# A change to a kernel

A Trainium2 kernel in raw Bass for eight cores. Each change is traced through the code before it is run; then its result is given, and at the end why.

## The inputs

From the reference program:

~~~python
D_MODEL = 1024
BATCH = 32
SEQ = 2048
DEPTH = 4
MEM_LEN = 256
POOL_WIDTH = D_MODEL // 4
POOL_GROUPS = 4
POOL_WINDOWS = (2, 4, 8, 16)
HEAD_DIM = 64
ATTN_WIDTH = 3 * D_MODEL // 8
ATTN_HEADS = ATTN_WIDTH // HEAD_DIM
DILATED_PATTERNS = ((128, 1), (512, 4), (2048, 16))
ATTN_BLOCK = 128
LRU_WIDTH = 3 * D_MODEL // 8
LRU_BLOCKS = 6
LRU_CONV = 4
LRU_C = 8.0
MIX_WIDTH = POOL_WIDTH + ATTN_WIDTH + LRU_WIDTH
IN_WIDTH = POOL_WIDTH + 3 * ATTN_WIDTH + 2 * LRU_WIDTH
MEM_HEADS = 4
MEM_HEAD_DIM = D_MODEL // MEM_HEADS
D_FF = 2816
FFN_CONV = 3
EPS = 1e-6
def setup_inputs(seed: int = 0) -> dict:
    key = jax.random.key(seed)
    ks = jax.random.split(key, 32)
    L = DEPTH
    gw = POOL_WIDTH // POOL_GROUPS
    bw = LRU_WIDTH // LRU_BLOCKS
    def nrm(k, shape, scale):
        return jax.random.normal(k, shape, jnp.float32) * scale
    a0 = jax.random.uniform(ks[14], (L, LRU_WIDTH), jnp.float32, 0.9, 0.999)
    return {
        'x': nrm(ks[0], (BATCH, SEQ, D_MODEL), 1.0),
        'mem': nrm(ks[1], (BATCH, MEM_LEN, D_MODEL), 1.0),
        'norm_mix': 1.0 + nrm(ks[2], (L, D_MODEL), 0.1),
        'w_in': nrm(ks[3], (L, D_MODEL, IN_WIDTH), D_MODEL ** -0.5),
        'pool_w': nrm(ks[4], (L, POOL_GROUPS, gw, gw), gw ** -0.5),
        'pool_scale': 1.0 + nrm(ks[5], (L, POOL_WIDTH), 0.1),
        'q_gain': 1.0 + nrm(ks[6], (L, HEAD_DIM), 0.1),
        'k_gain': 1.0 + nrm(ks[7], (L, HEAD_DIM), 0.1),
        'lru_conv_w': nrm(ks[8], (L, LRU_CONV, LRU_WIDTH), LRU_CONV ** -0.5),
        'lru_conv_b': nrm(ks[9], (L, LRU_WIDTH), 0.02),
        'lru_wa': nrm(ks[10], (L, LRU_BLOCKS, bw, bw), bw ** -0.5),
        'lru_ba': nrm(ks[11], (L, LRU_WIDTH), 0.02),
        'lru_wx': nrm(ks[12], (L, LRU_BLOCKS, bw, bw), bw ** -0.5),
        'lru_bx': nrm(ks[13], (L, LRU_WIDTH), 0.02),
        'lru_lambda': jnp.log(a0) - jnp.log1p(-a0),
        'w_out': nrm(ks[15], (L, MIX_WIDTH, D_MODEL), MIX_WIDTH ** -0.5),
        'norm_mem': 1.0 + nrm(ks[16], (L, D_MODEL), 0.1),
        'norm_memkv': 1.0 + nrm(ks[17], (L, D_MODEL), 0.1),
        'w_q_mem': nrm(ks[18], (L, D_MODEL, D_MODEL), D_MODEL ** -0.5),
        'w_kv_mem': nrm(ks[19], (L, D_MODEL, 2 * D_MODEL), D_MODEL ** -0.5),
        'mq_gain': 1.0 + nrm(ks[20], (L, MEM_HEAD_DIM), 0.1),
        'mk_gain': 1.0 + nrm(ks[21], (L, MEM_HEAD_DIM), 0.1),
        'w_o_mem': nrm(ks[22], (L, D_MODEL, D_MODEL), D_MODEL ** -0.5),
        'norm_ffn': 1.0 + nrm(ks[23], (L, D_MODEL), 0.1),
        'w_up': nrm(ks[24], (L, D_MODEL, 2 * D_FF), D_MODEL ** -0.5),
        'ffn_conv_w': nrm(ks[25], (L, FFN_CONV, D_FF), FFN_CONV ** -0.5),
        'ffn_conv_b': nrm(ks[26], (L, D_FF), 0.02),
        'w_down': nrm(ks[27], (L, D_FF, D_MODEL), D_FF ** -0.5),
    }
~~~

## The kernel

This version passes the check below. Parts that the changes do not touch are left out, as marked.

~~~python
import bisect
from contextlib import ExitStack
import numpy as np
import concourse.bass as bass
import concourse.mybir as mybir
from concourse.bass_utils import run_bass_kernel_spmd
F32 = mybir.dt.float32
BF16 = mybir.dt.bfloat16
AF = mybir.ActivationFunctionType
ALU = mybir.AluOpType
D = 1024
SEQ = 2048
DEPTH = 4
NCORE = 8
MEM = 256
DFF = 2816
NJ = DFF // 128
HJ = NJ // 2
INW = 2176
EPS = 1e-6
TT = 512
NTT = SEQ // TT
PATTERNS = ((128, 1), (512, 4), (2048, 16))
NWF = 3
NWM = 3
# ... lines 26 to 31 stand in the diff
class _Op:
    __slots__ = ("eng", "fns", "deps", "sig", "semi", "val", "dma", "dsem", "dval", "idx", "prio", "cost", "tab", "kb",
                 "nwait", "succ", "t0", "stg", "ts")
class Prog:
    ENGS = ("pe", "act", "dve", "pool", "sp")
    LAT = {"pe": 0.22, "act": 0.16, "dve": 0.12, "pool": 0.2, "sp": 0.1}
    TABLE = 1.28
    def __init__(self, nc, es):
        self.nc = nc
        self.es = es
        self.ops = []
# ... lines 43 to 46 left out
        self.rank = 0
        self.stg = ''
# ... lines 49 to 51 left out
    def op(self, eng, fns, reads=(), writes=(), dma=None, cost=0.1, tab=None, kb=0):
        o = _Op()
        o.eng = eng
        o.fns = fns if isinstance(fns, list) else [fns]
        o.sig = False
        o.dma = dma
        o.idx = len(self.ops)
        o.prio = (self.rank, o.idx)
        o.cost = cost
        o.tab = tab
        o.kb = kb
        o.stg = self.stg
# ... lines 64 to 66 left out
        for k in reads:
            w = lastw.get(k)
            if w is not None:
                deps.add(w)
            if k[0] in ("M", "F"):
                deps.update(x for x in readers.get(k, ()) if x.eng != eng)
# ... lines 73 to 83 left out
        for k in reads:
# ... lines 85 to 87 left out
            else:
                rl.append(o)
        self.ops.append(o)
# ... lines 91 to 97 left out
    def pe(self, fns, r=(), w=()):
        fl = fns if isinstance(fns, list) else [fns]
        c = 0.0
        for f in fl:
            c += max(self._free(f[1][2]), 64) / 2400.0 + 0.004
        return self.op("pe", fl, r, w, cost=c)
    def act(self, fn, r=(), w=()):
        kw = fn[2]
        c = 0.165 + self._free(kw["out"]) / 1200.0
        for k in ("scale", "bias"):
            if not isinstance(kw.get(k, 0.0), (int, float)):
                c += 0.05
        f = kw["func"]
        tab = None
        if f in (AF.Gelu_apprx_tanh, AF.Tanh):
            tab = "G"
        elif f in (AF.Exp, AF.Ln):
            tab = "E"
        return self.op("act", fn, r, w, cost=c, tab=tab)
# ... lines 117 to 125 left out
            c = 0.15 + n / 960.0
        if m == "tensor_tensor" and o.dtype == BF16 and kw["in0"].dtype == BF16 and kw["in1"].dtype == BF16:
            c = 0.15 + n / 1900.0
        return self.op("dve", fn, r, w, cost=c)
    def pool(self, fn, r=(), w=()):
# ... lines 131 to 137 stand in the diff
            o.nwait = len(o.deps)
        for o in ops:
            for d in o.deps:
                d.succ.append(o)
        ready = {e: [] for e in self.ENGS}
# ... lines 143 to 153 left out
        def make_ready(o, t):
            o.t0 = t
            lst = aready[o.tab] if o.eng == "act" else ready[o.eng]
            bisect.insort(lst, (o.prio, o), key=lambda z: z[0])
        def pick_act(t):
            cur = table[0]
            best = None
            for tb in ((None, cur) if cur is not None else (None, "G", "E")):
# ... lines 162 to 164 left out
            if cur is not None:
                other = "E" if cur == "G" else "G"
# ... lines 167 to 178 left out
            aready[best[1].tab].pop(0)
# ... lines 180 to 211 left out
        while events:
            nt, _, kind, x = events.pop()
# ... lines 214 to 231 left out
        self.ops = order
    def emit(self):
# ... lines 234 to 239 left out
        cur = {}
        for o in self.ops:
            if o.dma is not None:
                ent = self.dma_sems.get(o.dma)
                if ent is None:
                    ent = [self._new_sem("d_" + o.dma), 0]
                    self.dma_sems[o.dma] = ent
# ... lines 247 to 267 left out
        def run(engname, e):
            waited = {}
            for o in per_eng[engname]:
                need = {}
                for d in o.deps:
                    if d.dma is not None:
                        j = bisect.bisect_left(dma_idx[d.dma], o.idx) - 1
                        sem, val = d.dsem, dma_hist[d.dma][j][1]
# ... lines 276 to 280 left out
                for key, (sem, val) in need.items():
                    if waited.get(key, 0) < val:
# ... lines 283 to 293 left out
        with nc.Block() as block:
            @block.tensor
            def _(e): run("pe", e)
            @block.scalar
            def _(e): run("act", e)
            @block.vector
            def _(e): run("dve", e)
            @block.gpsimd
            def _(e): run("pool", e)
            @block.sync
            def _(e): run("sp", e)
def _piece(W, rows, cols):
    blk = np.stack([np.concatenate([W[r:r + 128, c:c + 128] for c in cols], axis=1) for r in rows], axis=1)
    return blk.reshape(128, -1)
def weight_pieces_layer(inp, l):
# ... lines 309 to 318 left out
    rows = [640, 768, 896, 0, 128, 256, 384, 512]
# ... lines 320 to 333 left out
        for oc in range(8):
            out.append(("dn%d_%d" % (part, oc), HJ, 128, _piece(w_down, drows, [oc * 128])))
    return out
class SP:
# ... lines 338 to 345 left out
    PER_LAYER = n
# ... lines 347 to 376 left out
def const_tables():
    slopes = np.array([2.0 ** (-8.0 * (h + 1) / 6) for h in range(6)], np.float64)
    j = np.arange(128)[:, None].astype(np.float64); i = np.arange(128)[None, :].astype(np.float64)
    E = np.zeros((128, 18, 2, 128), np.float64)
    for p, (w, d) in enumerate(PATTERNS):
        for h in range(6):
            S = slopes[h] * d
# ... lines 384 to 391 left out
        for hh in range(2):
# ... lines 393 to 397 left out
def build_program(nseq=4, nlayers=DEPTH, piece_meta=None):
    nc = bass.Bass("TRN2", target_bir_lowering=False)
    per_layer_elems = sum(k * n for _, k, n in piece_meta)
# ... lines 401 to 408 left out
    hD = nc.dram_tensor("hD", [nseq, D, SEQ], F32, kind="Internal").ap()
    nfD = nc.dram_tensor("nfD", [2, NTT, 128, 8 * TT], BF16, kind="Internal").ap()
    es = ExitStack()
    with es:
        P = Prog(nc, es)
        sb = lambda name, shape, dt: es.enter_context(nc.sbuf_tensor(name, shape, dt))
        hn = sb("hn", [128, 8, SEQ], BF16)
        mix = sb("mix", [128, 8, SEQ], BF16)
        kv = sb("kv", [128, 2, SEQ], BF16)
        scr = sb("scr", [128, 12, TT], F32)
        smallb = sb("smallb", [128, 7, TT], BF16)
        rsb = sb("rsb", [128, 2, TT], F32)
        sqb = sb("sqb", [128, 4, TT], BF16)
        Eb = sb("Eb", [128, 18, 256], BF16)
        hnf = sb("hnf", [128, 2, 8, TT], BF16)
        ffa = sb("ffa", [128, HJ, 2 * TT], BF16)
# ... lines 425 to 428 left out
        spt = sb("spt", [128, DEPTH, SP.PER_LAYER], F32)
        bdt = sb("bdt", [128, 8, 128], BF16)
        cst = sb("cst", [128, 34], F32)
        der = sb("der", [128, 12], F32)
        tails = sb("tails", [128, NJ, 2], F32)
        onesd = sb("onesd", [128, 128], BF16)
        onesh = sb("onesh", [128, 128], BF16)
        ones = sb("ones", [128, 128], BF16)
        bones = sb("bones", [128, 128], BF16)
        ident = sb("ident", [128, 128], BF16)
        idf = scr[:, 11, 0:128]
        memn = smallb[:, 0:4, :].rearrange("p a b -> p (a b)").rearrange("p (c m) -> p c m", c=8)
# ... lines 441 to 449 stand in the diff
        psb_ = es.enter_context(nc.psum_tensor("psb", [128, TT], F32))
        psu = es.enter_context(nc.psum_tensor("psu", [128, TT], F32))
        psv = es.enter_context(nc.psum_tensor("psv", [128, TT], F32))
        mbank = [psM[:, 0, :], psM[:, 1, :], psa[:, :], psb_[:, :]]
        fbank = [psu[:, :], psv[:, :], psG[:, 0:TT], psG[:, TT:2 * TT]]
        FK = [("F", 2), ("F", 3), ("F", 0), ("F", 1)]
        st = {"m": 0, "wf": 0, "wm": 0, "sq": 0, "hc": 0, "t1": 0, "rs": 0}
# ... lines 457 to 460 left out
        def mb():
            i = nxt("m", 4)
            return mbank[i], ("M", i)
# ... lines 464 to 466 left out
        for i, (nm, kc, n) in enumerate(piece_meta):
            index[nm] = (o_, kc, n)
            o_ += kc * n
        def weight(ring, l, nm):
            off, kc, n = index[nm]
            off += l * per_layer_elems
            if ring == "wf":
                slot = nxt("wf", NWF)
                dst = wfs[:, slot, 0:kc * n]
            else:
                slot = nxt("wm", NWM)
                dst = wms[:, slot, 0:kc * n]
            key = (ring, slot)
            P.dma(_I("dma_start", out=dst, in_=wst[:, off:off + kc * n]), "%s%d" % (ring, slot), kc * n * 128 * 2 / 1000.0,
                  w=[key], q="pool")
            return dst.rearrange("p (k n) -> p k n", k=kc), key
        P.dma(_I("dma_start", out=spt[:].rearrange("p a b -> p (a b)"), in_=spd), "c0", 300, w=["spt"])
        P.dma(_I("dma_start", out=cst[:], in_=cstd), "c1", 20, w=["cst"])
        P.dma(_I("dma_start", out=Eb[:].rearrange("p a b -> p (a b)"), in_=Ed), "c2", 1200, w=["Eb"], q="pool")
        P.dve(_I("memset", ones[:], 1.0), w=["ones"])
        P.dve(_I("memset", onesd[:], 1.0 / D), w=["onesd"])
        P.dve(_I("memset", onesh[:], 1.0 / 256.0), w=["onesh"])
        P.dve(_I("memset", bones[:], 0.0), w=["bones"])
        P.dve(_I("memset", bones[0:64, 0:64], 1.0 / 64.0), w=["bones"])
        P.dve(_I("memset", bones[64:128, 64:128], 1.0 / 64.0), w=["bones"])
        P.pool(_I("memset", idf[:], 1.0), w=[("scr", 11)])
        P.pool(_I("affine_select", out=idf[:], in_=idf[:], pattern=[[-1, 128]], compare_op=ALU.is_equal,
                  fill=0.0, base=0, channel_multiplier=1), r=[("scr", 11)], w=[("scr", 11)])
        P.dve(_I("tensor_copy", out=ident[:], in_=idf[:]), r=[("scr", 11)], w=["ident"])
# ... lines 496 to 504 stand in the diff
            P.dve(_I("tensor_tensor", out=out, in0=a, in1=b, op=op), r=r, w=w)
        def stt(out, a, s, b, r, w, op0=ALU.mult, op1=ALU.mult):
            P.dve(_I("scalar_tensor_tensor", out=out, in0=a, scalar=s, in1=b, op0=op0, op1=op1), r=r, w=w)
        def ts_(out, a, s1, s2, op0, op1, r, w):
            if op1 is None:
# ... lines 510 to 512 left out
        def S(i): return scr[:, i, :]
        def SK(i): return ("scr", i)
        def rstd(ps, pk, N):
            slot = nxt("rs", 2)
            rs = rsb[:, slot, 0:N]
            act(rs, ps[:, 0:N], AF.Ln, [pk], [("rsb", slot)], bias=EPS)
            act(rs, rs, AF.Exp, [("rsb", slot)], [("rsb", slot)], scale=-0.5)
            return rs, ("rsb", slot)
        def sumsq(srcs, keys, wmat, wkey, N):
            ps, pk = mb()
            n = len(srcs)
            for i in range(n):
                q = nxt("sq", 4)
                sq = sqb[:, q, 0:N]
                act(sq, srcs[i], AF.Square, [keys[i]] if not isinstance(keys[i], list) else keys[i], [("sqb", q)])
# ... lines 528 to 536 stand in the diff
            P.dma(_I("dma_start", out=bdt[:].rearrange("p a b -> p (a b)"), in_=bdd[:, l * 1024:(l + 1) * 1024]), "bd", 262,
                  w=["bdt"], q="pool")
            act(der[:, 0:3], spc(l, "llam", 0, 3), AF.Exp, ["spt"], ["der"], scale=-1.0)
            act(der[:, 0:3], der[:, 0:3], AF.Ln, ["der"], ["der"], bias=1.0)
            ts_(der[:, 0:3], der[:, 0:3], -4.0, None, ALU.mult, None, ["der"], ["der"])
            ts_(der[:, 3:4], spc(l, "q_gain"), 0.125, None, ALU.mult, None, ["spt", "der"], ["der"])
            ts_(der[:, 4:6], spc(l, "mqg", 0, 2), 1.0 / 16.0, None, ALU.mult, None, ["spt", "der"], ["der"])
            ts_(der[:, 6:9], spc(l, "lba", 0, 3), 0.5, None, ALU.mult, None, ["spt", "der"], ["der"])
            ts_(der[:, 9:12], spc(l, "lbx", 0, 3), 0.5, None, ALU.mult, None, ["spt", "der"], ["der"])
        def norm1(s, l):
            src = hsrc(s, l)
            for tt in range(NTT):
                ts = slice(tt * TT, (tt + 1) * TT)
                sl = [(8 * tt + c) % 12 for c in range(8)]
                for c in range(8):
                    P.dma(_I("dma_start", out=S(sl[c]), in_=src[s, c * 128:(c + 1) * 128, ts]), "nx%d" % sl[c], 262,
                          r=[("hD", s, c, tt)], w=[SK(sl[c])])
                rs, rk = sumsq([S(i) for i in sl], [SK(i) for i in sl], onesd, "onesd", TT)
                for c in range(8):
                    stt(hn[:, c, ts], S(sl[c]), spc(l, "g_mix", c), rs, [SK(sl[c]), rk, "spt"], [("hn", c, tt)])
        def qkv_units(l, c):
            w = {}
            def unit(i, tt):
# ... lines 560 to 563 left out
                wp, wk = w["qk"] if i < 2 else w["v"]
                cb = i if i < 2 else 0
                ts = slice(tt * TT, (tt + 1) * TT)
                ps, pk = mb()
                mm_group(ps, pk, [wp[:, kc, cb * 128:(cb + 1) * 128] for kc in range(8)], [hn[:, kc, ts] for kc in range(8)],
                         [wk] + hnk(tt))
                if i == 2:
                    act(kv[:, 1, ts], ps, AF.Identity, [pk], [("kv", 1, tt)])
                    return
                rs, rk = sumsq([ps], [pk], bones, "bones", TT)
                if i == 0:
                    stt(mix[:, 5 + c, ts], ps, der[:, 3:4], rs, [pk, rk, "der"], [("mix", 5 + c, tt)])
                else:
                    stt(kv[:, 0, ts], ps, spc(l, "k_gain"), rs, [pk, rk, "spt"], [("kv", 0, tt)])
            return [lambda i=i, tt=tt: unit(i, tt) for i in range(3) for tt in range(NTT)]
        def stage_lru(l, fill):
# ... lines 580 to 582 left out
            def a_unit(n):
# ... lines 584 to 587 left out
                wp, wk = wps[j]
                ts = slice(tt * TT, (tt + 1) * TT)
# ... lines 590 to 604 left out
            def b_unit(n):
                j, tt = units[n]
                ts = slice(tt * TT, (tt + 1) * TT)
# ... lines 608 to 641 left out
        def stage_pool(l):
            wp, wk = weight("wm", l, "pool")
# ... lines 644 to 650 left out
            for c in range(2):
                for tt in range(NTT):
                    ts = slice(tt * TT, (tt + 1) * TT)
# ... lines 654 to 664 left out
                pl = mix[:, 3 + c, :]
                plk = [("mix", 3 + c, tt) for tt in range(NTT)]
                for (lo, hi, F, fk) in ((0, 64, sA, AK), (64, 128, sB, BK)):
                    stt(pl[lo:hi, 16:SEQ], F[lo:hi, 16:SEQ], cst[lo:hi, 32 + c:33 + c], u[lo:hi, 16:SEQ],
                        fk + UK + ["cst"], plk, op1=ALU.subtract)
                    tt_(F[lo:hi, 0:16], F[lo:hi, 0:16], cst[lo:hi, c * 16:(c + 1) * 16], ALU.mult, fk + ["cst"], fk)
                    tt_(pl[lo:hi, 0:16], F[lo:hi, 0:16], u[lo:hi, 0:16], ALU.subtract, fk + UK, plk)
                for tt in range(NTT):
                    ts = slice(tt * TT, (tt + 1) * TT)
                    ps, pk = mb()
                    mm_group(ps, pk, [bdt[:, c, :]], [mix[:, 3 + c, ts]], ["bdt", ("mix", 3 + c, tt)])
                    act(mix[:, 3 + c, ts], ps, AF.Identity, [pk, "spt"], [("mix", 3 + c, tt)], scale=spc(l, "pool_scale", c))
        def stage_attn(c, first):
            acc = scr[:, 0:8, :].rearrange("p (a b) c -> p a (b c)", a=2)
            vt = scr[:, 8:12, :].rearrange("p a b -> p (a b)").bitcast(BF16).rearrange("p (n h k) -> p n h k", n=16, h=2)
            def VK(n): return SK(8 + n // 4)
            if first:
                P.pool(_I("memset", vt[:, :, :, 64:128].rearrange("p n h k -> p (n h) k"), 1.0), w=[SK(i) for i in range(8, 12)])
            qa = [("mix", 5 + c, tt) for tt in range(NTT)]
            ka = [("kv", 0, tt) for tt in range(NTT)]
            va = [("kv", 1, tt) for tt in range(NTT)]
            qx = mix[:, 5 + c, :]
            kx = kv[:, 0, :]
            vx = kv[:, 1, :]
            for p, (w_, d) in enumerate(PATTERNS):
                nb = (SEQ // d) // 128
                tiles = [(r, kb) for r in range(d) for kb in range(nb)]
                def tok(n, cnt=128):
                    r, kb = tiles[n]
                    s0 = kb * 128 * d + r
                    return slice(s0, s0 + (cnt - 1) * d + 1, d)
                def vbatch(b):
                    ob = 2 + b % 2
                    P.pe([_I("matmul", mbank[ob][:, i * 128:(i + 1) * 128], vx[:, tok(4 * b + i)], ident[:], start=True, stop=True)
                          for i in range(4)], r=va + ["ident"], w=[("M", ob)])
                    act(vt[:, 4 * b:4 * b + 4, :, 0:64].rearrange("p n h k -> p (n h) k"),
                        mbank[ob].rearrange("p (n k) -> p n k", k=64), AF.Identity, [("M", ob)], [SK(8 + b)])
# ... lines 702 to 717 stand in the diff
                    fns = []
                    rk = set()
                    for hh in range(2):
                        for b in range(2):
                            n = 2 * m + b
                            kb = tiles[n][1]
                            reg = o[:, hh * 256 + b * 128:hh * 256 + (b + 1) * 128]
# ... lines 725 to 733 stand in the diff
                    if nb > 1:
                        av_ = acc[:, :, tok(2 * m, 256)]
                        ov = o.rearrange("p (a b) -> p a b", a=2)
                        s0 = kb * 128 * d
                        tts = range(s0 // TT, (s0 + 256 * d - 1) // TT + 1)
                    else:
                        av_ = acc.rearrange("p a (i r) -> p a i r", r=d)[:, :, :, r:r + 2].rearrange("p a i r -> p a r i")
                        ov = o.rearrange("p (a r i) -> p a r i", a=2, r=2)
                        tts = range(NTT)
                    ak = [SK(hh * 4 + tt) for hh in range(2) for tt in tts]
                    if p == 0:
# ... lines 745 to 757 stand in the diff
                ak = [SK(tt), SK(4 + tt)]
                rk = [("rsb", 0), ("rsb", 1)]
                act(tmp, acc[64:128, :, ts], AF.Ln, ak, rk)
                act(tmp, tmp, AF.Exp, rk, rk, scale=-1.0)
                for hh in range(2):
                    tt_(mix[hh * 64:(hh + 1) * 64, 5 + c, ts], acc[0:64, hh, ts], tmp[:, hh, :], ALU.mult, ak + rk,
                        [("mix", 5 + c, tt)])
        def mem_kv(l, s):
            memf = scr[:, 0:4, :].rearrange("p a b -> p (a b)").rearrange("p (c m) -> p c m", c=8)
            MK = [SK(i) for i in range(4)]
            MNK = [("smb", i) for i in range(4)]; KNK = [SK(4), SK(5)]; VMK = [SK(6), SK(7)]
            P.dma(_I("dma_start", out=memf, in_=memT[s].rearrange("(c p) m -> p c m", p=128)), "memf", 1049, w=MK)
            rs, rk = sumsq([memf[:, c, :] for c in range(8)], [MK] * 8, onesd, "onesd", MEM)
            for c in range(8):
                stt(memn[:, c, :], memf[:, c, :], spc(l, "g_memkv", c), rs, MK + [rk, "spt"], MNK)
            for i in range(4):
                wp, wk = weight("wm", l, "mk%d" % i)
                bj = []
                for j in range(2):
                    ps, pk = mb()
                    bj.append((ps, pk))
                    mm_group(ps[:, 0:MEM], pk, [wp[:, kc, j * 128:(j + 1) * 128] for kc in range(8)],
                             [memn[:, kc, :] for kc in range(8)], [wk] + MNK)
                rs, rk = sumsq([b[0][:, 0:MEM] for b in bj], [b[1] for b in bj], onesh, "onesh", MEM)
                for j in range(2):
                    stt(kn[:, 2 * i + j, :], bj[j][0][:, 0:MEM], spc(l, "mkg", j), rs, [bj[j][1], rk, "spt"], KNK)
            for i in range(4):
                wp, wk = weight("wm", l, "mv%d" % i)
                for mbk in range(2):
                    ps, pk = mb()
# ... lines 788 to 852 stand in the diff
            norm1(s, l)
            P.stg = '%d.%d lru' % (l, s)
            fill = qkv_units(l, 0)
            stage_lru(l, fill)
            for f in fill:
                f()
            P.stg = '%d.%d pool' % (l, s)
            stage_pool(l)
            for c in range(3):
                P.stg = '%d.%d attn%d' % (l, s, c)
                if c > 0:
                    for f in qkv_units(l, c):
                        f()
# ... lines 866 to 877 stand in the diff
                          r=[("nfD", s % 2, tt)], w=[("hnf", t2)])
                for part in range(2):
                    P.stg = '%d.%d F%d%d' % (l, s, blk, part)
                    for jj in range(HJ):
                        j = part * HJ + jj
                        wp, wk = weight("wf", l, "up%d" % j)
                        sl = nxt("t1", NT1)
# ... lines 885 to 891 stand in the diff
                            k1 = ("t1", sl, t2)
                            act(t1[:, hs], psG[:, hs], AF.Identity, [("F", t2), "spt"], [k1], scale=w0, bias=spc(l, "fcb", j))
                            a = t2 * TT
                            e = a + TT
                            gk = [("F", 0)] if t2 == 0 else [("F", 0), ("F", 1)]
                            for k, wv in ((1, w1), (2, w2)):
                                lo = a if t2 == 1 else k
                                stt(t1[:, lo:e], psG[:, lo - k:e - k], wv, t1[:, lo:e], gk + [k1, "spt"], [k1], op1=ALU.add)
                            if t2 == 0 and blk == 1:
                                stt(t1[:, 0:2], tails[:, j, 0:2], w2, t1[:, 0:2], [("tl", j), k1, "spt"], [k1], op1=ALU.add)
                                stt(t1[:, 0:1], tails[:, j, 1:2], w1, t1[:, 0:1], [("tl", j), k1, "spt"], [k1], op1=ALU.add)
                        if blk == 0:
                            P.dve(_I("tensor_copy", out=tails[:, j, :], in_=psG[:, 2 * TT - 2:2 * TT]), r=[("F", 1)], w=[("tl", j)])
                        tk = [("t1", sl, 0), ("t1", sl, 1)]
                        act(t1, t1, AF.Gelu_apprx_tanh, tk, tk)
# ... lines 907 to 913 stand in the diff
                        wp, wk = weight("wf", l, "dn%d_%d" % (part, oc))
                        for t2 in range(2):
                            tt = 2 * blk + t2
                            ts = slice(tt * TT, (tt + 1) * TT)
                            hs = nxt("hc", NHC)
                            P.dma(_I("dma_start", out=hch[:, hs, :], in_=hD[s, oc * 128:(oc + 1) * 128, ts]), "hl%d" % hs, 262,
                                  r=[("hD", s, oc, tt)], w=[("hch", hs)])
# ... lines 921 to 927 stand in the diff
                            wkey = ("out", s, oc, tt) if fin else ("hD", s, oc, tt)
                            P.dma(_I("dma_start", out=dst[s, oc * 128:(oc + 1) * 128, ts], in_=hch[:, hs, :]), "hw%d" % hs, 262,
                                  r=[("hch", hs)], w=[wkey])
        jobs = []
        for s0 in range(0, nseq, 2):
            for l in range(nlayers):
                for s in range(s0, min(s0 + 2, nseq)):
# ... lines 935 to 948 stand in the diff
        build_program.est = P.est
        build_program.P = P
    return nc
def host_prepare(inp, nlayers=DEPTH):
    pieces = [weight_pieces_layer(inp, l) for l in range(DEPTH)]
    meta = [(nm, k, n) for nm, k, n, _ in pieces[0]]
    wst = np.concatenate([a for l in range(DEPTH) for _, _, _, a in pieces[l]], axis=1)
# ... lines 956 to 959 left out
def kernel(**inputs):
    inp = {k: np.asarray(v) for k, v in inputs.items()}
# ... lines 962 to 969 left out
    for c in range(NCORE):
# ... lines 971 to 973 left out
        in_maps.append(m)
# ... lines 975 to 977 left out
~~~

## The check

Each version is built for the chip and then run in the instruction-level simulator with its race detector on. The run must end, and the outputs must be finite and agree with the reference within bounds. A version can fail by a data race, a semaphore race, a deadlock, NaN or inf, wrong values, a read of memory that it has not written, or a refusal by the build. The simulator fills memory that was never written with NaN and refuses most reads of bytes that still belong to an earlier tile.

## Change 1, to the kernel above

~~~diff
--- before.py
+++ after.py
@@ -26,6 +26,9 @@
 SLOT_E = 2048
 NT1 = 3
 NHC = 3
+LAG = 2
+NSB = 7
+FCUT = 3
 SEM_LIMIT = 30000
 def _I(m, *a, **k):
     return (m, a, k)
@@ -131,7 +134,29 @@
         return self.op("pool", fn, r, w, cost=1.0)
     def dma(self, fn, sem, kb, r=(), w=(), q="sp"):
         return self.op(q, fn, r, w, dma=sem, cost=0.55 if q == "pool" else 0.08, kb=kb)
+    MW = (("norm1", 60.0), ("lru", 140.0), ("pool", 40.0), ("attn0", 80.0), ("attn1", 90.0), ("attn2", 90.0),
+          ("memkv", 30.0), ("tail0", 150.0), ("tail1", 150.0))
+    FW = (("F00", 1.0), ("F01", 1.0), ("F10", 1.0), ("F11", 1.0))
+    FSPAN = (-0.03, 0.95)
+    def balance(self):
+        groups = {}
+        for o in self.ops:
+            groups.setdefault((o.prio[0], o.stg), []).append(o)
+        span = {}
+        for tab, (lo, hi) in ((self.MW, (0.0, 1.0)), (self.FW, self.FSPAN)):
+            tot = sum(w for _, w in tab)
+            c = 0.0
+            for nm, w in tab:
+                span[nm] = (lo + (hi - lo) * c / tot, lo + (hi - lo) * (c + w) / tot)
+                c += w
+        for (rank, stg), ol in groups.items():
+            nm = stg.split(' ')[-1]
+            a, b = span.get(nm, (0.0, 0.0))
+            n = len(ol)
+            for i, o in enumerate(ol):
+                o.prio = (rank + a + (b - a) * i / n, o.idx)
     def schedule(self):
+        self.balance()
         ops = self.ops
         for o in ops:
             o.succ = []
@@ -441,9 +466,6 @@
         kn = scr[:, 4:6, :].rearrange("p a b -> p (a b)").bitcast(BF16).rearrange("p (c m) -> p c m", c=8)
         vmem = scr[:, 6:8, :].rearrange("p a b -> p (a b)").bitcast(BF16).rearrange("p (c m) -> p c m", c=2)
         hnflat = hn[:].rearrange("p a b -> p (a b)")
-        HT = hnflat[:, 0:8192].bitcast(F32).rearrange("p (c t) -> p c t", c=8)
-        TP = hnflat[:, 8192:12288].rearrange("p (c t) -> p c t", c=8)
-        TQ = hnflat[:, 12288:16384].rearrange("p (c t) -> p c t", c=8)
         psM = es.enter_context(nc.psum_tensor("psM", [128, 2, TT], F32))
         psG = es.enter_context(nc.psum_tensor("psG", [128, 2 * TT], F32))
         psa = es.enter_context(nc.psum_tensor("psa", [128, TT], F32))
@@ -496,9 +518,11 @@
         def spc(l, name, j=0, w=1):
             o = SP.off[name] + j
             return spt[:, l, o:o + w]
-        def mm_group(ps, pk, lhs, rhs, rkeys):
+        def mm_group(ps, pk, lhs, rhs, rkeys, cut=64):
             n = len(lhs)
-            P.pe([_I("matmul", ps, lhs[i], rhs[i], start=(i == 0), stop=(i == n - 1)) for i in range(n)], r=rkeys, w=[pk])
+            for a in range(0, n, cut):
+                P.pe([_I("matmul", ps, lhs[i], rhs[i], start=(i == 0), stop=(i == n - 1)) for i in range(a, min(a + cut, n))],
+                     r=rkeys, w=[pk])
         def act(out, in_, func, r, w, **k):
             P.act(_I("activation", out=out, in_=in_, func=func, **k), r=r, w=w)
         def tt_(out, a, b, op, r, w):
@@ -528,9 +552,6 @@
                 P.pe(_I("matmul", ps[:, 0:N], wmat[:], sq, start=(i == 0), stop=(i == n - 1)), r=[("sqb", q), wkey], w=[pk])
             return rstd(ps, pk, N)
         def hnk(tt): return [("hn", c, tt) for c in range(8)]
-        def HTK(c): return [("hn", c // 2, 2 * (c % 2)), ("hn", c // 2, 2 * (c % 2) + 1)]
-        def TPK(c): return ("hn", 4 + c // 4, c % 4)
-        def TQK(c): return ("hn", 6 + c // 4, c % 4)
         def hsrc(s, l):
             return xT if l == 0 else hD
         def setup(l):
@@ -702,16 +723,18 @@
                 def scores(n):
                     r, kb = tiles[n]
                     W = 256 if kb + 1 < nb else 128
+                    sb_ = n % 2
+                    sv = psM[:, sb_, :].rearrange("p (a b) -> p a b", a=2)
+                    fns = []
                     for hh in range(2):
                         rows = slice(hh * 64, (hh + 1) * 64)
-                        P.pe(_I("matmul", psM[:, hh, 0:W], kx[rows, tok(n)], qx[rows, tok(n, W)], start=True, stop=True),
-                             r=qa + ka, w=[("M", hh)])
-                    es_ = 4 + n % 3
-                    pe_ = smallb[:, es_, :].rearrange("p (a b) -> p a b", a=2)
-                    act(pe_[:, :, 0:W], psM[:, :, 0:W], AF.Exp, [("M", 0), ("M", 1)], [("smb", es_)])
-                    pt = smallb[:, n % 4, :].rearrange("p (a b) -> p a b", a=2)
-                    tt_(pt[:, :, 0:W], pe_[:, :, 0:W], Eb[:, p * 6 + 2 * c:p * 6 + 2 * c + 2, 0:W], ALU.mult,
-                        [("smb", es_), "Eb"], [("smb", n % 4)])
+                        fns.append(_I("matmul", sv[:, hh, 0:W], kx[rows, tok(n)], qx[rows, tok(n, W)], start=True, stop=True))
+                    P.pe(fns, r=qa + ka, w=[("M", sb_)])
+                    sl = n % NSB
+                    pt = smallb[:, sl, :].rearrange("p (a b) -> p a b", a=2)
+                    act(pt[:, :, 0:W], sv[:, :, 0:W], AF.Exp, [("M", sb_)], [("smb", sl)])
+                    tt_(pt[:, :, 0:W], pt[:, :, 0:W], Eb[:, p * 6 + 2 * c:p * 6 + 2 * c + 2, 0:W], ALU.mult,
+                        [("smb", sl), "Eb"], [("smb", sl)])
                 def av(m):
                     ob = 2 + m % 2
                     o = mbank[ob]
@@ -725,9 +748,9 @@
                             src = [(n, 0)] + ([(n - 1, 1)] if kb > 0 else [])
                             for i, (t, half) in enumerate(src):
                                 fns.append(_I("matmul", reg, vt[:, t, hh, :],
-                                              smallb[:, t % 4, hh * 256 + half * 128:hh * 256 + half * 128 + 128],
+                                              smallb[:, t % NSB, hh * 256 + half * 128:hh * 256 + half * 128 + 128],
                                               start=(i == 0), stop=(i == len(src) - 1)))
-                                rk.add(("smb", t % 4))
+                                rk.add(("smb", t % NSB))
                                 rk.add(VK(t))
                     P.pe(fns, r=sorted(rk), w=[("M", ob)])
                     r, kb = tiles[2 * m]
@@ -745,13 +768,17 @@
                         P.dve(_I("tensor_copy", out=av_, in_=ov), r=[("M", ob)], w=ak)
                     else:
                         tt_(av_, ov, av_, ALU.add, [("M", ob)] + ak, ak)
+                done = 0
                 for b in range(4):
                     vbatch(b)
                     for n in range(4 * b, 4 * b + 4):
-                        if n >= 3 and n % 2 == 1:
-                            av((n - 3) // 2)
+                        if n % 2 == 0 and n >= LAG + 2:
+                            av(done)
+                            done += 1
                         scores(n)
-                av(7)
+                while done < 8:
+                    av(done)
+                    done += 1
             tmp = rsb[0:64, :, :]
             for tt in range(NTT):
                 ts = slice(tt * TT, (tt + 1) * TT)
@@ -788,65 +815,88 @@
                     mm_group(ps[:, 0:256], pk, [memn[:, kc, mbk * 128:(mbk + 1) * 128] for kc in range(8)],
                              [wp[:, kc, :] for kc in range(8)], [wk] + MNK)
                     act(vmem[:, mbk, i * 256:(i + 1) * 256], ps[:, 0:256], AF.Identity, [pk], VMK)
-        def tail_tile(l, s, tt):
+        def tail_pair(l, s, pr):
             KNK = [SK(4), SK(5)]; VMK = [SK(6), SK(7)]
-            ts = slice(tt * TT, (tt + 1) * TT)
             src = hsrc(s, l)
-            for c in range(8):
-                P.dma(_I("dma_start", out=HT[:, c, :], in_=src[s, c * 128:(c + 1) * 128, ts]), "ht%d" % c, 262,
-                      r=[("hD", s, c, tt)], w=HTK(c))
-            def proj_add(nm, rhs, rkeys):
+            tts = (2 * pr, 2 * pr + 1)
+            tsl = [slice(tt * TT, (tt + 1) * TT) for tt in tts]
+            def H(q, c):
+                o = q * 8192 + c * 1024
+                return hnflat[:, o:o + 1024].bitcast(F32)
+            def HK(q, c):
+                return [("hn", 4 * q + c // 2, 2 * (c % 2)), ("hn", 4 * q + c // 2, 2 * (c % 2) + 1)]
+            def TPc(q, c):
+                return mix[:, c, tsl[q]]
+            def TPK(q, c):
+                return ("mix", c, tts[q])
+            tq1 = scr[:, 0:4, :].rearrange("p a b -> p (a b)").bitcast(BF16)
+            def TQc(q, c):
+                return kv[:, c // 4, (c % 4) * TT:(c % 4 + 1) * TT] if q == 0 else tq1[:, c * TT:(c + 1) * TT]
+            def TQK(q, c):
+                return ("kv", c // 4, c % 4) if q == 0 else SK(c // 2)
+            for q in range(2):
+                for c in range(8):
+                    P.dma(_I("dma_start", out=H(q, c), in_=src[s, c * 128:(c + 1) * 128, tsl[q]]), "ht%d%d" % (q, c), 262,
+                          r=[("hD", s, c, tts[q])], w=HK(q, c))
+            def proj_add(nm, ch, chk):
                 for i in range(4):
                     wp, wk = weight("wm", l, "%s%d" % (nm, i))
-                    for m in range(2):
-                        oc = 2 * i + m
-                        ps, pk = mb()
-                        mm_group(ps, pk, [wp[:, kc, m * 128:(m + 1) * 128] for kc in range(8)], rhs, [wk] + rkeys)
-                        tt_(HT[:, oc, :], ps, HT[:, oc, :], ALU.add, [pk] + HTK(oc), HTK(oc))
-            def norm(gname, dst, dk):
-                rs, rk = sumsq([HT[:, c, :] for c in range(8)], [HTK(c) for c in range(8)], onesd, "onesd", TT)
+                    for q in range(2):
+                        for m in range(2):
+                            oc = 2 * i + m
+                            ps, pk = mb()
+                            mm_group(ps, pk, [wp[:, kc, m * 128:(m + 1) * 128] for kc in range(8)],
+                                     [ch(q, k) for k in range(8)], [wk] + [chk(q, k) for k in range(8)])
+                            tt_(H(q, oc), ps, H(q, oc), ALU.add, [pk] + HK(q, oc), HK(q, oc))
+            def norm(gname, q):
+                rs, rk = sumsq([H(q, c) for c in range(8)], [HK(q, c) for c in range(8)], onesd, "onesd", TT)
                 for c in range(8):
-                    stt(dst[:, c, :], HT[:, c, :], spc(l, gname, c), rs, HTK(c) + [rk, "spt"], [dk(c)])
-            proj_add("wo", [mix[:, k, ts] for k in range(8)], [("mix", k, tt) for k in range(8)])
-            norm("g_mem", TP, TPK)
+                    stt(TPc(q, c), H(q, c), spc(l, gname, c), rs, HK(q, c) + [rk, "spt"], [TPK(q, c)])
+            proj_add("wo", TPc, TPK)
+            for q in range(2):
+                norm("g_mem", q)
             for i in range(4):
                 wp, wk = weight("wm", l, "mq%d" % i)
-                bj = []
-                for j in range(2):
+                for q in range(2):
+                    bj = []
+                    for j in range(2):
+                        ps, pk = mb()
+                        bj.append((ps, pk))
+                        mm_group(ps, pk, [wp[:, kc, j * 128:(j + 1) * 128] for kc in range(8)], [TPc(q, kc) for kc in range(8)],
+                                 [wk] + [TPK(q, kc) for kc in range(8)])
+                    rs, rk = sumsq([b[0] for b in bj], [b[1] for b in bj], onesh, "onesh", TT)
+                    for j in range(2):
+                        stt(TQc(q, 2 * i + j), bj[j][0], der[:, 4 + j:5 + j], rs, [bj[j][1], rk, "der"], [TQK(q, 2 * i + j)])
+            for i in range(4):
+                for q in range(2):
+                    pts = []
+                    for mbk in range(2):
+                        ps, pk = mb()
+                        mm_group(ps, pk, [kn[:, 2 * i + j, mbk * 128:(mbk + 1) * 128] for j in range(2)],
+                                 [TQc(q, 2 * i + j) for j in range(2)], KNK + [TQK(q, 2 * i + j) for j in range(2)])
+                        sl = mbk + 2 * ((2 * i + q) % 3)
+                        act(smallb[:, sl, :], ps, AF.Exp, [pk], [("smb", sl)])
+                        pts.append((smallb[:, sl, :], ("smb", sl)))
                     ps, pk = mb()
-                    bj.append((ps, pk))
-                    mm_group(ps, pk, [wp[:, kc, j * 128:(j + 1) * 128] for kc in range(8)], [TP[:, kc, :] for kc in range(8)],
-                             [wk] + [TPK(kc) for kc in range(8)])
-                rs, rk = sumsq([b[0] for b in bj], [b[1] for b in bj], onesh, "onesh", TT)
-                for j in range(2):
-                    stt(TQ[:, 2 * i + j, :], bj[j][0], der[:, 4 + j:5 + j], rs, [bj[j][1], rk, "der"], [TQK(2 * i + j)])
-            for i in range(4):
-                pts = []
-                for mbk in range(2):
-                    ps, pk = mb()
-                    mm_group(ps, pk, [kn[:, 2 * i + j, mbk * 128:(mbk + 1) * 128] for j in range(2)],
-                             [TQ[:, 2 * i + j, :] for j in range(2)], KNK + [TQK(2 * i + j) for j in range(2)])
-                    sl = mbk + 2 * (i % 2)
-                    act(smallb[:, sl, :], ps, AF.Exp, [pk], [("smb", sl)])
-                    pts.append((smallb[:, sl, :], ("smb", sl)))
-                ps, pk = mb()
-                mm_group(ps, pk, [ones[:], ones[:]], [pts[0][0], pts[1][0]], ["ones", pts[0][1], pts[1][1]])
-                rd = S(8 + (i % 2))
-                rdk = SK(8 + (i % 2))
-                act(rd, ps, AF.Ln, [pk], [rdk])
-                act(rd, rd, AF.Exp, [rdk], [rdk], scale=-1.0)
-                for j in range(2):
-                    ps, pk = mb()
-                    mm_group(ps, pk, [vmem[:, mbk, i * 256 + j * 128:i * 256 + (j + 1) * 128] for mbk in range(2)],
-                             [pts[0][0], pts[1][0]], VMK + [pts[0][1], pts[1][1]])
-                    tt_(TP[:, 2 * i + j, :], ps, rd, ALU.mult, [pk, rdk], [TPK(2 * i + j)])
-            proj_add("mo", [TP[:, k, :] for k in range(8)], [TPK(k) for k in range(8)])
-            norm("g_ffn", TQ, TQK)
-            for c in range(8):
-                P.dma(_I("dma_start", out=hD[s, c * 128:(c + 1) * 128, ts], in_=HT[:, c, :]), "hs%d" % c, 262,
-                      r=HTK(c), w=[("hD", s, c, tt)])
-            P.dma(_I("dma_start", out=nfD[s % 2, tt], in_=TQ[:].rearrange("p c t -> p (c t)")), "nf", 1049,
-                  r=[TQK(c) for c in range(8)], w=[("nfD", s % 2, tt)])
+                    mm_group(ps, pk, [ones[:], ones[:]], [pts[0][0], pts[1][0]], ["ones", pts[0][1], pts[1][1]])
+                    ri = 8 + (2 * i + q) % 4
+                    rd = S(ri)
+                    rdk = SK(ri)
+                    act(rd, ps, AF.Ln, [pk], [rdk])
+                    act(rd, rd, AF.Exp, [rdk], [rdk], scale=-1.0)
+                    for j in range(2):
+                        ps, pk = mb()
+                        mm_group(ps, pk, [vmem[:, mbk, i * 256 + j * 128:i * 256 + (j + 1) * 128] for mbk in range(2)],
+                                 [pts[0][0], pts[1][0]], VMK + [pts[0][1], pts[1][1]])
+                        tt_(TQc(q, 2 * i + j), ps, rd, ALU.mult, [pk, rdk], [TQK(q, 2 * i + j)])
+            proj_add("mo", TQc, TQK)
+            for q in range(2):
+                norm("g_ffn", q)
+                for c in range(8):
+                    P.dma(_I("dma_start", out=hD[s, c * 128:(c + 1) * 128, tsl[q]], in_=H(q, c)), "hs%d%d" % (q, c), 262,
+                          r=HK(q, c), w=[("hD", s, c, tts[q])])
+                P.dma(_I("dma_start", out=nfD[s % 2, tts[q]].rearrange("p (c t) -> p c t", c=8), in_=mix[:, :, tsl[q]]),
+                      "nf%d" % q, 1049, r=[TPK(q, c) for c in range(8)], w=[("nfD", s % 2, tts[q])])
         def M_job(s, l):
             P.stg = '%d.%d norm1' % (l, s)
             setup(l)
@@ -866,12 +916,13 @@
                 stage_attn(c, c == 0)
             P.stg = '%d.%d memkv' % (l, s)
             mem_kv(l, s)
-            for tt in range(NTT):
-                P.stg = '%d.%d tail%d' % (l, s, tt)
-                tail_tile(l, s, tt)
+            for pr in range(2):
+                P.stg = '%d.%d tail%d' % (l, s, pr)
+                tail_pair(l, s, pr)
         def F_job(s, l):
             last = l == nlayers - 1
             for blk in range(2):
+                P.stg = '%d.%d F%d0' % (l, s, blk)
                 for t2 in range(2):
                     tt = 2 * blk + t2
                     P.dma(_I("dma_start", out=hnf[:, t2, :, :].rearrange("p c t -> p (c t)"), in_=nfD[s % 2, tt]), "hf%d" % t2, 1049,
@@ -885,7 +936,7 @@
                         t1 = t1b[:, sl, :]
                         for t2 in range(2):
                             mm_group(psG[:, t2 * TT:(t2 + 1) * TT], ("F", t2), [wp[:, kc, 0:128] for kc in range(8)],
-                                     [hnf[:, t2, kc, :] for kc in range(8)], [wk, ("hnf", t2)])
+                                     [hnf[:, t2, kc, :] for kc in range(8)], [wk, ("hnf", t2)], FCUT)
                         w0 = spc(l, "fcw", j); w1 = spc(l, "fcw", 22 + j); w2 = spc(l, "fcw", 44 + j)
                         for t2 in range(2):
                             hs = slice(t2 * TT, (t2 + 1) * TT)
@@ -907,7 +958,7 @@
                         for t2 in range(2):
                             ps, pk = fbank[t2], FK[t2]
                             mm_group(ps, pk, [wp[:, kc, 128:256] for kc in range(8)], [hnf[:, t2, kc, :] for kc in range(8)],
-                                     [wk, ("hnf", t2)])
+                                     [wk, ("hnf", t2)], FCUT)
                             tt_(ffa[:, jj, t2 * TT:(t2 + 1) * TT], ps, t1[:, t2 * TT:(t2 + 1) * TT], ALU.mult, [pk] + tk,
                                 [("ffa", jj, t2)])
                     for oc in range(8):
@@ -921,7 +972,7 @@
                             b = (2 * oc + t2) % 4
                             ps, pk = fbank[b], FK[b]
                             mm_group(ps, pk, [wp[:, k, :] for k in range(HJ)], [ffa[:, k, t2 * TT:(t2 + 1) * TT] for k in range(HJ)],
-                                     [wk] + [("ffa", k, t2) for k in range(HJ)])
+                                     [wk] + [("ffa", k, t2) for k in range(HJ)], FCUT)
                             tt_(hch[:, hs, :], ps, hch[:, hs, :], ALU.add, [pk, ("hch", hs)], [("hch", hs)])
                             fin = last and part == 1
                             dst = outT if fin else hD
@@ -935,14 +986,15 @@
                     jobs.append((s, l))
         for k, (s, l) in enumerate(jobs):
             if k > 0 and jobs[k - 1][0] != s:
-                P.rank = 2 * k + 1
+                P.rank = k
                 F_job(*jobs[k - 1])
-            P.rank = 2 * k
+            P.rank = k
             M_job(s, l)
             if k + 1 == len(jobs) or jobs[k + 1][0] == s:
-                P.rank = 2 * k + 3
+                P.rank = k + 1
                 F_job(s, l)
         P.rank = 10 ** 6
+        P.stg = 'end'
         P.op("sp", lambda e: None, [("out", s, oc, tt) for s in range(nseq) for oc in range(8) for tt in range(NTT)])
         P.schedule()
         P.emit()
~~~

### Trace

1. The hunks, in order.
- Constants `LAG = 2`, `NSB = 7`, `FCUT = 3`.
- `balance()` rewrites `o.prio` per stage, and `schedule` calls it first.
- The views `HT`, `TP`, `TQ` of `hn` are removed.
- `mm_group` gains `cut` and splits one group into several PE ops on the same key.
- `HTK`, `TPK`, `TQK` are removed at top level.
- `scores` puts both heads into `psM[:, n % 2, :]` in one PE op. Exp goes to `smallb[:, n % 7]`, and the multiply by `Eb` is in place.
- `av` reads `smallb[:, t % NSB]`.
- The `av` schedule is lagged with the counter `done`.
- `tail_pair` handles two tiles. `H` fills all of `hn`, `TPc` is `mix`, and `TQc` is `kv` or `scr[0:4]`. New DMA semaphores are `ht%d%d`, `hs%d%d`, `nf%d`.
- `M_job` calls `tail_pair` twice, and `F_job` sets a stage name.
- Three FFN groups pass `FCUT`.
- Ranks change, and the stage 'end' is added.

2. The score matmuls. For hh = 0, `rows` is 0:64, so `kx[0:64, tok(n)]` and `qx[0:64, ...]` start at partition 0. For hh = 1 they start at partition 64. The Trainium skill, "TensorE: Matmul & The Clock Gate", states that the row tile position follows the start partition of `lhsT`/`rhs`. The two matmuls are therefore row tiles 0 and 64, with K = 64. It also states that such matmuls run concurrently in the array: they start and end in program order but overlap in time.

3. Where they write. `psM` is `[128, 2, TT]` fp32, so `psM[:, sb_, :]` is 512 × 4 = 2048 bytes, one bank. `sv[:, 0, 0:W]` covers columns 0..W-1 and `sv[:, 1, 0:W]` covers columns 256..256+W-1. Both outputs have M = 128, so both cover all four quadrants. At p = 0, d = 1, nb = 16, n = 0: W = 256, sb_ = 0. Head 0 writes bytes 0..1023 of bank 0 and head 1 writes bytes 1024..2047 of the same bank. Before the change the line was `psM[:, hh, 0:W]` with `w=[("M", hh)]`, one bank per row tile.

4. Does anything separate the two writes? Both sit in one list: `P.pe(fns, r=qa + ka, w=[("M", sb_)])`. Dependencies in `op` are built per op from its keys, and `run` computes `need` per op from `o.deps`. The lines that issue the `fns` are left out. The printed code gives no dependency between two entries of one op, so only queue order lies between them. The Trainium skill, "PSUM — Partial Sum Buffer", says different row tiles cannot access the same bank at the same time and software must synchronise them. It reports error 1004 for two such writes into one bank × quadrant at four or more fp32 columns per matmul. Here W is 256 or 128. The pair is a bank conflict on every call of `scores`, first at `scores(0)` of `attn0`, layer 0.

5. Written-bits of that pair. Both have `start=True, stop=True`. The second clears bits, not data, and nothing accumulates afterwards. Values would be intact apart from the collision.

6. The lag and the seven slots. `av` fires at even n ≥ 4: n = 4, 6, 8, 10, 12, 14 give m = 0..5, and the `while` gives 6 and 7, eight in all. `av(m)` comes before `scores(2m+4)` and reads tiles 2m-1, 2m, 2m+1. The scores written so far reach 2m+3, a span of five tiles in seven slots. For m = 1, tiles 1, 2, 3 sit in slots 1, 2, 3, and slot 1 is next written at n = 8. At the end `av(6)` reads tiles 11, 12, 13 in slots 4, 5, 6, while tiles 14 and 15 took slots 0 and 1. `smallb` has 7 slots, so index 6 is in range. The `vt` tiles needed by `av(m)` come from a `vbatch` issued earlier. `vbatch(1)` writes bank 3 before `av(0)` uses bank 2. `vbatch(2)` writes bank 2 after the evacuation of `av(0)`, ordered by `("M", ob)`.

7. The in-place multiply. `in0` and `out` are the identical pattern `pt[:, :, 0:W]`, so the overlap is exact, not partial. Key `("smb", sl)` orders it after the Exp. For W = 128 the columns 128:256 stay stale, but half 1 of tile n-1 is read only when kb > 0, and then tile n-1 had W = 256.

8. `mm_group` with cut 3. For n = 8 the ops cover i = 0-2, 3-5, 6-7, with `start` only at i = 0 and `stop` at i = 7. For HJ = 11 they cover 0-2, 3-5, 6-8, 9-10. M-job matmuls may now interleave, but they write `mbank`, not `fbank`, so no foreign `start` clears these bits. Another user of the same F key follows through the key chain, and the reader depends on the last writer. All these matmuls use K = 128, with no row tiles.

9. Keys of `H`. `H(q, c)` starts at q·8192 + c·1024 bf16 elements. Rows of `hn` are 2048 long, so the row is 4q + c//2 and the columns are (c%2)·1024 onward, which is tiles 2(c%2) and 2(c%2)+1. For q = 1, c = 7 the offset is 15360, row 7, tiles 2 and 3, ending at 16384. `HK` matches. The DMA writes each `H` before `proj_add` reads it.

10. `TPc`, `TQc`. `proj_add("wo")` reads `mix` tiles of the pair, and `norm` overwrites them only afterwards under `("mix", c, tt)`. Pair 1 uses tiles 2 and 3, untouched by pair 0. For q = 0, `kv[:, c//4, (c%4)·512...]` matches `("kv", c//4, c%4)`. For q = 1, `tq1` has 4096 bf16, chunk c lies in `scr` row c//2, key `SK(c // 2)`. `memf` in those rows is finished by then, and `kn` and `vmem` in rows 4-7 are not touched. `rd` takes rows 8..11. Its overwrite of the ones in `vt` is undone by the `first` memset in the next job. The final `tt_` into `TQc(q, 2i+j)` follows the score matmuls that read it, through the same key.

11. Banks and slots in the tail. The mq loop takes three `mb()` per q from a rotation of four, so the two `bj` banks and the `sumsq` bank differ. `sl` reaches 1 + 2·2 = 5. The `nfD` store has 128 × 8 runs of 1024 bytes, in the `(c t)` order that the `hnf` load expects.

12. Priorities and semaphores. `balance` changes only the order among ready ops, and the `deps` stay. The DMA semaphores grow by 8 + 8 + 1 = 17, and each `ht`/`hs` name belongs to one buffer. The lines for semaphore allocation are left out. SBUF does not grow.

13. Weighing. Steps 5 to 12 close. The build has no visible ground for refusal, since each matmul output stays inside one bank and the operands are legal. The fault of steps 2 to 4 holds on every schedule, because both matmuls are adjacent in one op, and it is met in the first attention stage. The forecast is a PSUM bank conflict between row tiles 0 and 64 in `scores`, reported as a data race.

Verdict before the run: it fails with a data race (chance of passing: 14 in 100).

### Result

The version failed with a data race.

~~~text
PsumBankConflict: PSUM bank conflict (core 0): PE WRITE(psM) and the earlier PE WRITE(psM) both use PSUM bank 0, partitions 0-31, and nothing orders them: the earlier instruction is PE instruction #425 and engine PE is only synchronized with PE instructions through #421. PSUM collision: two Tensor Engine matmuls from different row tiles (stationary operands at SBUF partitions 0 and 64, tiling mode 64x128) write the same PSUM bank quadrant (partitions 0-127 and 0-127) without ordering. The PE array runs different row tiles of one tiling mode concurrently; on trn2 this is NRT error 1004 (PSUM_COLLISION) at 4 or more fp32 columns per matmul and silently wrong sums at 1-2 columns.
Prior Instruction I-595 :  PE Matmult out=[dt.float32@psM_set:[[1024, 128], [1, 256]]] in=[dt.bfloat16@mix_set+10240:[[16384, 64], [1, 256]], dt.bfloat16@kv_set:[[4096, 64], [1, 128]]] start_tensor_calc=True stop_tensor_calc=True tile_size=(64, 128) tile_position=(0, 0) 
Current Instruction I-596 :  PE Matmult out=[dt.float32@psM_set+256:[[1024, 128], [1, 256]]] in=[dt.bfloat16@mix_set+1058816:[[16384, 64], [1, 256]], dt.bfloat16@kv_set+262144:[[4096, 64], [1, 128]]] start_tensor_calc=True stop_tensor_calc=True tile_size=(64, 128) tile_position=(64, 0)  update:S[e_pe_25]++1
~~~

## Trying a fix

Steps 2 to 4 found this. I-595 and I-596 are the two `fns` of one `scores` op: positions (0, 0) and (64, 0), psM offsets 0 and +256, both bank 0. Only queue order lies between them, so each head needs its own bank.

~~~diff
--- before.py
+++ after.py
@@ -724,14 +724,12 @@
                     r, kb = tiles[n]
                     W = 256 if kb + 1 < nb else 128
-                    sb_ = n % 2
-                    sv = psM[:, sb_, :].rearrange("p (a b) -> p a b", a=2)
                     fns = []
                     for hh in range(2):
                         rows = slice(hh * 64, (hh + 1) * 64)
-                        fns.append(_I("matmul", sv[:, hh, 0:W], kx[rows, tok(n)], qx[rows, tok(n, W)], start=True, stop=True))
-                    P.pe(fns, r=qa + ka, w=[("M", sb_)])
+                        fns.append(_I("matmul", psM[:, hh, 0:W], kx[rows, tok(n)], qx[rows, tok(n, W)], start=True, stop=True))
+                    P.pe(fns, r=qa + ka, w=[("M", 0), ("M", 1)])
                     sl = n % NSB
                     pt = smallb[:, sl, :].rearrange("p (a b) -> p a b", a=2)
-                    act(pt[:, :, 0:W], sv[:, :, 0:W], AF.Exp, [("M", sb_)], [("smb", sl)])
+                    act(pt[:, :, 0:W], psM[:, :, 0:W], AF.Exp, [("M", 0), ("M", 1)], [("smb", sl)])
                     tt_(pt[:, :, 0:W], pt[:, :, 0:W], Eb[:, p * 6 + 2 * c:p * 6 + 2 * c + 2, 0:W], ALU.mult,
                         [("smb", sl), "Eb"], [("smb", sl)])
~~~

Row tile 0 now writes only bank 0 and row tile 64 only bank 1, as in the passing kernel. Both keys make the next pair wait for the Exp. The single op, seven slots, lag and in-place multiply stay, and no memory or bank is added. The remaining risk is a second fault behind the first, mostly in the reordered schedule or in the `nf0` and `nf1` semaphores, whose two stores per job use different `mix` tiles. Chance of passing: 77 in 100.

The patched version passed the check.

The run confirms that one bank per head closes the conflict and that the rest of the change passes with it; the patched version was not run on a chip. The patch cures the fault. It gives up the alternation by `n % 2`: each `scores` call again takes both banks, so its matmuls wait for the previous Exp. "each head needs its own bank" is too strong: a semaphore wait between the two matmuls would also order them.

## Why change 1 failed

The kernel before the change was protected by `psM[:, hh, 0:W]`, one bank per row tile.

A chip would be harmed: the skill page reports error 1004 at four or more fp32 columns (not run on a chip here).

The trace in hindsight. Steps 2 to 4 decided it. The count in step 12 holds: `ht` goes from 8 to 16, `hs` from 8 to 16 and `nf` from 1 to 2, which is 17 more. Step 4 rested on left-out issue lines; the message settles that nothing orders the pair. Step 12 rested on left-out semaphore allocation; the build succeeded. The patched version leaves the code of steps 6 and 8 to 12 alone and keeps the in-place multiply of step 7, and it passed in the simulator.

To carry over. When a change packs several matmul outputs into one PSUM bank, compare the start partitions of their stationary operands: matmuls with K < 128 from different row tiles of one tiling mode whose outputs share a 32-partition quadrant need separate banks, or a wait or an explicit drain between them, even when their columns are disjoint.
